# Decoder with S5 scan, latent attention, mixed attention heads, gated MLPs

A Trainium2 kernel in Tile, and a series of changes to it. Each change is traced through the code, then its result is given.

The kernel keeps activations as 16 chunks of 128 features in `X` and streams weights that are split into high and low parts, so that three matmuls give near-fp32 products. Inside `block1`, the generator `s5` runs a state-space layer over 8 chunks in 16 steps: `bu` projects two 32-channel blocks into `ps`, `table` builds rotation tables, `tensor_tensor_scan` runs the decay, and matmuls with `C` form the output. Generators such as `s5`, `weights` and the attention heads are resumed by `pump` when the modelled clocks `self.t`, `V.clk`, `H.clk` and `G.clk`, or a condition that the generator yields, allow it. Those clocks only choose the order in which instructions are emitted. The order between engines on the chip comes from semaphores that the tile framework derives from the reads and writes of each tile.

## The inputs

The reference program's inputs, by name, type and shape:

~~~text
x: float32 [1, 256, 2048]
meta_tokens: float32 [16, 2048]
mix_norm: float32 [1, 2048]
w_in: float32 [1, 2048, 1856]
lam_re: float32 [1, 64, 64]
lam_im: float32 [1, 64, 64]
log_dt: float32 [1, 64]
b_re: float32 [1, 64, 64, 16]
b_im: float32 [1, 64, 64, 16]
c_re: float32 [1, 64, 16, 64]
c_im: float32 [1, 64, 16, 64]
d_skip: float32 [1, 1024]
w_glu: float32 [1, 1024, 1024]
b_glu: float32 [1, 1024]
q_a_norm: float32 [1, 512]
w_q_b: float32 [1, 512, 1536]
kv_a_norm: float32 [1, 256]
w_kv_b: float32 [1, 256, 2048]
out_norm_ssm: float32 [1, 1024]
out_norm_attn: float32 [1, 1024]
w_out: float32 [1, 2048, 2048]
ffn_norm: float32 [1, 2048]
w_up: float32 [1, 2048, 11008]
conv_w: float32 [1, 3, 5504]
conv_b: float32 [1, 5504]
w_down: float32 [1, 5504, 2048]
final_norm: float32 [2048]
norm_mix_pre_2: float32 [2, 2048]
norm_mix_post_2: float32 [2, 2048]
norm_mlp_pre_2: float32 [2, 2048]
norm_mlp_post_2: float32 [2, 2048]
w_in_2: float32 [2, 2048, 5904]
w_out_2: float32 [2, 2048, 2048]
nsa_pe_k_2: float32 [2, 32, 128]
nsa_pe_v_2: float32 [2, 32, 128]
nsa_cmp_k1_2: float32 [2, 4096, 256]
nsa_cmp_k2_2: float32 [2, 256, 128]
nsa_cmp_v1_2: float32 [2, 4096, 256]
nsa_cmp_v2_2: float32 [2, 256, 128]
fox_forget_bias_2: float32 [2, 4]
diff_lambda_2: float32 [2, 4, 64]
diff_norm_2: float32 [2, 128]
mlp_w_up_2: float32 [2, 2048, 11264]
mlp_conv_w_2: float32 [2, 3, 11264]
mlp_conv_b_2: float32 [2, 11264]
mlp_w_down_2: float32 [2, 5632, 2048]
~~~

## The kernel

This version passes the check below. Parts that the changes do not touch are left out, as marked.

~~~python
import math
from collections import deque
from contextlib import ExitStack
import numpy as np
import concourse.bass as bass
import concourse.tile as tile
from concourse import mybir
import concourse._compat as _compat
def _quiet(msg, *args, **kwargs):
    kwargs.pop("level", None)
_compat.warn_once_per_call_stack = _quiet
_compat.log.warn_once_per_call_stack = _quiet
F32 = mybir.dt.float32
F32R = mybir.dt.float32r
AF = mybir.ActivationFunctionType
OP = mybir.AluOpType
AX = mybir.AxisListType
PSUM = bass.MemoryType.PSUM
EPS = 1e-6
NEG = -1e30
D = 2048
L = 272
LQ = 258
S = 256
CB = 16
NP1 = 43
NP2 = 44
TWO_PI = 2.0 * math.pi
def _blk(w, ks, cols):
    return np.concatenate([w[k * 128:(k + 1) * 128, cols] for k in ks], axis=1)
def _tiles(*ts):
    return np.concatenate([np.arange(t * 128, t * 128 + 128) for t in ts])
# ... lines 33 to 65 left out
def _down(w, n):
    out = [w[k * 128:(k + 1) * 128] for k in range(n - 4)]
    for j in range(4):
        out.append(_blk(w, range(n - 4, n), np.arange(j * 512, j * 512 + 512)))
    return out
A_SEQ = [0, 3, 1, 2]
# ... lines 72 to 75 left out
    def group(cols):
        for h in range(4):
            u = _blk(w, range(4 * h, 4 * h + 4), cols)
            if u.shape[1] < 2048:
                u = np.concatenate([u, np.zeros((128, 2048 - u.shape[1]), np.float32)], axis=1)
            out.append(u)
# ... lines 82 to 103 left out
def _cols(v):
    return np.ascontiguousarray(np.asarray(v, np.float32).reshape(-1, 128).T)
def _tables(pos, half, theta_pow, rows):
    f = np.float32
    inv = theta_pow
    ang = pos.astype(f)[:, None] * inv.astype(f)[None, :]
    return np.cos(ang).T.astype(f), np.sin(ang).T.astype(f)
def _consts1():
# ... lines 112 to 115 left out
    C = np.concatenate([cos] * 4, 0)
    Sn = np.concatenate([sin] * 4, 0)
    R = np.zeros((128, 128), f)
# ... lines 119 to 133 left out
def _consts2():
# ... lines 135 to 163 left out
    for name, rot, blocks in (("A", 32, (0,)), ("D", 16, (0, 64))):
# ... lines 165 to 167 left out
        C = np.ones((128, S), f)
        Sn = np.zeros((128, S), f)
        R = np.zeros((128, 128), f)
# ... lines 171 to 184 left out
def layout(i):
    i = {k: np.asarray(v) for k, v in i.items()}
    f = np.float32
    A = {}
# ... lines 189 to 232 left out
    def __init__(self, k, eng, fixed, per):
        self.k, self.eng, self.fixed, self.per = k, eng, fixed, per
        self.clk = 0.0
    def __getattr__(self, name):
        f = getattr(self.eng, name)
        def call(out, *a, **kw):
            n = 1
            for d in out.shape[1:]:
                n *= d
            self.clk = max(self.clk, self.k.t) + self.fixed + self.per * n
            return f(out, *a, **kw)
        return call
class _Side:
    def __init__(self, gen):
        self.gen, self.ready, self.done = gen, 0.0, False
class Kern:
    NRAW = 5
    NQ = 8
    def __init__(self, ctx, tc, A, out, parts, taps):
# ... lines 252 to 271 left out
        self.X = p.tile([128, 16, L], F32, name="X")
        self.xp = self.pool("xp")
        self.xh, self.xl = [None] * 16, [None] * 16
        self.ident = p.tile([128, 128], F32, name="ident")
        self.ones = p.tile([128, 2], F32, name="ones")
        self.mhalf = p.tile([128, 4], F32, name="mhalf")
# ... lines 278 to 283 left out
        self.P2 = [pp.tile([128, 2, 512], F32, name="ps%d" % b) for b in range(4)]
        self.B = [self.P2[b // 2][:, b % 2] for b in range(8)]
    def pool(self, name, bufs=1, st=None, **kw):
        return (st or self.ctx).enter_context(self.tc.tile_pool(name=name, bufs=bufs, reuse_waits="tile", **kw))
    def slot(self, name, c, dt=F32R):
        pool = self.xp if name[0] == "x" else self.yp
        return pool.tile([128, L], dt, name="%s%d" % (name, c))
    def newx(self, c):
        self.xh[c], self.xl[c] = self.slot("xh", c), self.slot("xl", c)
        return self.xh[c], self.xl[c]
    def tap(self, name, ap):
        if name in self.taps:
            self.nc.gpsimd.dma_start(self.taps[name], ap)
    def pump(self):
        for s in list(self.sides):
            while not s.done and self._ok(s):
                self._step(s)
        self.sides = [s for s in self.sides if not s.done]
    def _ok(self, s):
        if callable(s.ready):
            return s.ready()
        lag = self.t + 2500
        return s.ready <= self.t and self.V.clk <= lag and self.H.clk <= lag
    def _step(self, s):
        try:
            r = next(s.gen)
            s.ready = r if callable(r) else self.t + (r or 0.0)
        except StopIteration:
            s.done = True
    def side(self, gen):
        s = _Side(gen)
        self.sides.append(s)
        return s
    def run_until(self, cond):
        while not cond():
            self.pump()
            if not cond():
                self.t += 100
    def after(self, *engines, extra=150):
        return max([e.clk for e in engines]) + extra - self.t
    def mm(self, out, lhsT, rhs, start=True, stop=True, n=None, **kw):
        n = n or out.shape[-1]
        c = max(107.0, n / 2.4) * (4 if lhsT.dtype == F32 else 1)
        self.t += c
        self.nc.tensor.matmul(out, lhsT, rhs, start=start, stop=stop, skip_group_check=True, **kw)
    def tr(self, out, in_):
        k = in_.shape[0]
        self.t += 109.0
        self.nc.tensor.transpose(out, in_, self.ident[:k, :k])
    def load_ahead(self, upto):
        while self.nl < min(upto, 2 * len(self.units)):
# ... lines 335 to 337 left out
            r = self.wraw.tile([128, 1024], F32, name="wr")
# ... lines 339 to 341 left out
    def split(self):
# ... lines 343 to 348 left out
        h = self.wh.tile([128, 512], F32R, name="wh")
        l = self.wl.tile([128, 512], F32R, name="wl")
# ... lines 351 to 359 left out
    def next(self):
        while self.ns < self.np + self.NQ - 1 and self.split():
            pass
        self.np += 1
        h, l, at = self.ready.popleft()
        self.t = max(self.t, at)
        return h, l
    def mm3(self, acc, wh, wl, xh, xl, start, stop):
        nc = self.nc
        n = acc.shape[-1]
        self.t += 3 * max(107.0, n / 2.4)
        nc.tensor.matmul(acc, wh, xh, start=start, stop=False, skip_group_check=True)
        nc.tensor.matmul(acc, wl, xh, start=False, stop=False, skip_group_check=True)
        nc.tensor.matmul(acc, wh, xl, start=False, stop=stop, skip_group_check=True)
    def acc4(self, b, n):
        if n > 256:
            return [self.B[b + a][:, :n] for a in range(4)]
        return [self.B[b + a // 2][:, (a % 2) * 256:(a % 2) * 256 + n] for a in range(4)]
# ... lines 378 to 403 left out
    def m2(self, b, xh, xl, f, pre=None):
# ... lines 405 to 411 left out
        return acc
    def split_act(self, hi, lo, src, gain):
        if gain is None:
            self.H.activation(hi, src, AF.Copy)
            self.V.tensor_tensor(lo, src, hi.bitcast(F32), OP.subtract)
        else:
            self.H.activation(hi, src, AF.Copy, scale=gain)
            self.V.scalar_tensor_tensor(lo, src, gain, hi.bitcast(F32), OP.mult, OP.subtract)
    def square(self, acc, src, first, eng=None):
        if first:
            self.H.activation(acc, src, AF.Square)
        else:
            n = acc.shape[-1]
            sq = self.work.tile([128, L], F32, name="sq")
            self.H.activation(sq[:, :n], src, AF.Square)
            (eng or self.G).tensor_tensor(acc, acc, sq[:, :n], OP.add)
    def stats(self, acc, n, nfeat, bank, rB, r_tok=None):
        nt = -(-n // 128)
        r = r_tok if r_tok is not None else self.small.tile([128, 4], F32, name="rtok")
        ms = self.small.tile([128, 4], F32, name="ms")
# ... lines 432 to 443 left out
    def now(self, gen):
        s = _Side(gen)
        while not s.done:
            self._step(s)
            if not s.done and not callable(s.ready):
                self.t = max(self.t, s.ready)
    def start(self):
        nc = self.nc
        nc.vector.memset(self.ones, 1.0)
        nc.vector.memset(self.mhalf, -0.5)
    def block1(self):
        nc, A = self.nc, self.A
        V, G, H = self.V, self.G, self.H
        self.g1 = self.keep.tile([128, 86], F32, name="g1")
# ... lines 458 to 473 left out
        s5p = sp.tile([128, 96], F32, name="s5p")
        nc.gpsimd.dma_start(s5p, A["s5"])
        c1 = sp.tile([128, 1488], F32, name="c1")
# ... lines 477 to 484 left out
        kpe = sp.tile([128, L], F32, name="kpe")
        rB = sp.tile([128, L], F32, name="rB1")
        acc0 = self.work.tile([128, L], F32, name="acc")
        def chunk(c):
            xc = self.X[:, c]
            self.split_act(*self.newx(c), xc, gn["mix"][:, c:c + 1])
            self.square(acc0, xc, c == 0)
        state = dict(u=0, s5=0, c=0)
        def pre(i):
            while state["c"] < min(16, 2 * i + 4):
                chunk(state["c"])
                state["c"] += 1
# ... lines 497 to 499 left out
        def banks():
            tg[0] ^= 1
            return [self.B[2 * tg[0]], self.B[2 * tg[0] + 1]]
# ... lines 503 to 506 left out
        def first_evac(acc):
            yield from self.stats(acc0, L, D, self.B[7], rB)
            for a in range(2):
                V.tensor_tensor(two_(u[a]), two(acc[a]), two(rB), OP.mult)
            state["u"] = 2
# ... lines 512 to 522 left out
        accq = self.work.tile([128, L], F32, name="acc")
        qa_ = [(self.slot("yh", 8 + c), self.slot("yl", 8 + c)) for c in range(4)]
        qah = lambda c: (qa_[c][0][:, :LQ], qa_[c][1][:, :LQ])
        for t in range(0, 4, 2):
            acc = [b[:, :LQ] for b in banks()]
            self.pair(acc, 16, xs258)
            for a in range(2):
                raw = self.work.tile([128, L], F32, name="ra")[:, :LQ]
# ... lines 531 to 533 left out
        rqB = sp.tile([128, L], F32, name="rqB")
        rkB = sp.tile([128, L], F32, name="rkB")
        rkt = sp.tile([128, 4], F32, name="rkt")
        sq_ = self.side(self.stats(accq[:, :LQ], LQ, 512, self.B[7], rqB))
        acck = self.work.tile([128, L], F32, name="acc")
# ... lines 539 to 542 left out
        for a in range(2):
            raw = self.work.tile([128, L], F32, name="ra")
# ... lines 545 to 557 left out
        def rope(dst, n, c0):
# ... lines 559 to 561 left out
            a = self.work.tile([128, L], F32, name="ra")[:, :n]
# ... lines 563 to 602 left out
        accb = self.work.tile([128, L], F32, name="acc")[:, :LQ]
        self.mla(sp, cc, qn, qpe, kn, kpe, vv, yh, yl, accb, gn["oattn"])
        rbB = sp.tile([128, L], F32, name="rbB")
# ... lines 606 to 610 left out
        for t in range(0, 16, 2):
# ... lines 612 to 615 left out
            for a in range(2):
                tmp = self.work.tile([128, L], F32, name="ra")[:, :LQ]
# ... lines 618 to 621 left out
        acca = self.work.tile([128, L], F32, name="acc")[:, :LQ]
        def gsplit(c):
            a, b = self.newx(c)
            H.activation(ysm[c], ysm[c], AF.Gelu_apprx_tanh)
            self.split_act(a[:, :LQ], b[:, :LQ], ysm[c][:, 14:L], None)
        state["c"] = 0
        def gpre(i):
            while state["c"] < min(8, i + 3):
                gsplit(state["c"])
                state["c"] += 1
        for gq in range(2):
            acc = self.s4(4 * gq, range(8), lambda k: (self.xh[k][:, :LQ], self.xl[k][:, :LQ]), LQ, gpre if gq == 0 else None)
            for a in range(4):
                j = 4 * gq + a
                sg = self.work.tile([128, L], F32, name="ra")[:, :LQ]
                H.activation(sg, acc[a], AF.Sigmoid, bias=gn["bglu"][:, j:j + 1])
                ya = self.work.tile([128, L], F32, name="ra")[:, :LQ]
# ... lines 639 to 643 left out
        raB = sp.tile([128, L], F32, name="rqB")
        sa_ = self.side(self.stats(acca, LQ, 1024, self.B[7], raB))
        accf = self.work.tile([128, L], F32, name="acc")[:, :LQ]
        for t in range(0, 16, 2):
# ... lines 648 to 651 left out
            for a in range(2):
                c = t + a
                tmp = self.work.tile([128, L], F32, name="ra")[:, :LQ]
# ... lines 655 to 664 left out
        hh = fp.tile([128, NP1, S], F32, name="hh")
        cw = fp.tile([128, NP1, 4], F32, name="cw1")
        nc.gpsimd.dma_start(cw, A["cw1"].rearrange("p (a b) -> p a b", b=4))
        rfB = fp.tile([128, L], F32, name="rfB")
        sf_ = self.side(self.stats(accf, LQ, D, self.B[7], rfB))
        xf = lambda k, a: (self.xh[k][:, 2 * a:LQ], self.xl[k][:, 2 * a:LQ])
        for j in range(NP1):
# ... lines 672 to 676 left out
            gt = fp2.tile([128, LQ], F32, name="gt")
            V.tensor_tensor(gt, acc[0], rfB[:, :LQ], OP.mult)
            vt = fp2.tile([128, S], F32, name="vt")
            V.tensor_tensor(vt, acc[1], rfB[:, 2:LQ], OP.mult)
            cv = self.conv(fp2, gt, cw[:, j], "cv")
            sg = fp2.tile([128, S], F32, name="sg")
# ... lines 683 to 685 left out
        accx = self.work.tile([128, L], F32, name="acc")[:, :S]
        rxB = self.work.tile([128, L], F32, name="rP")
        def ev1(c, ps):
            xc = self.X[:, c, CB:L]
            V.tensor_tensor(xc, xc, ps, OP.add)
            self.square(accx, xc, c == 0, V)
        self.down_tail(fp2, hh, NP1, ev1)
        self.now(self.stats(accx, S, D, self.B[0], rxB))
        def upd(c):
            xc = self.X[:, c, CB:L]
            V.scalar_tensor_tensor(xc, xc, gn["fin"][:, c:c + 1], rxB[:, :S], OP.mult, OP.mult)
        ff.close()
        return upd
    def conv(self, pool, u, w, name):
        V = self.V
        n = u.shape[-1] - 2
        cv = pool.tile([128, S], F32, name=name)
# ... lines 703 to 706 left out
    def hsplit(self, pool, hh, k):
        a = pool.tile([128, S], F32R, name="hhh", bufs=5)
        b = pool.tile([128, S], F32R, name="hhl", bufs=5)
        self.split_act(a, b, hh[:, k], None)
        return a, b
# ... lines 712 to 724 left out
    def down_tail(self, pool, hh, n, evac):
# ... lines 726 to 728 left out
        for j in range(4):
            for i in range(4):
# ... lines 731 to 733 left out
                for a in range(4):
                    c = slice(a * 128, a * 128 + 128)
                    self.mm3(acc[4 * j + a], h[:, c], l[:, c], *xs[i], False, i == 3)
            for a in range(4):
                evac(4 * j + a, acc[4 * j + a])
    def s5(self, sp, sp2, s5p, cc, u, ys, gn, state):
        V, G, H, nc = self.V, self.G, self.H, self.nc
        J = L // 2
        prm = sp.tile([128, 16, 32], F32, name="s5prm")
        P = [prm[:, a] for a in range(16)]
        lre, lim, ldt = s5p[:, 0:32], s5p[:, 32:64], s5p[:, 64:96]
        dt, r, th, n, sn, cs, t0, t1, fre, fim, fr, r2, gre, gim, lr, li = P
        e = self.small.tile([128, 2], F32, name="e")
        V.memset(e, math.e)
        eb = e[:, 0:1].to_broadcast([128, 32])
        G.tensor_tensor(dt, eb, ldt, OP.pow)
        V.tensor_tensor(t0, lre, dt, OP.mult)
        V.tensor_tensor(th, lim, dt, OP.mult)
        G.tensor_tensor(r, eb, t0, OP.pow)
        V.tensor_tensor(r2, r, r, OP.mult)
        M = 12582912.0
        V.tensor_scalar(n, th, 1.0 / TWO_PI, M, OP.mult, OP.add)
# ... lines 756 to 759 left out
        for c in (c1, c2, c3):
            V.scalar_tensor_tensor(th, n, -c, th, OP.mult, OP.add)
        V.tensor_scalar(fr, th, 1.0 / TWO_PI, None, OP.mult)
        sc = 6.283185
        V.tensor_scalar(fr, fr, 0.5, -0.5, OP.min, OP.max)
        H.activation(t0, fr, AF.Sin, scale=0.5 * sc)
        H.activation(sn, fr, AF.Sin, scale=sc)
        V.tensor_tensor(t0, t0, t0, OP.mult)
        V.tensor_scalar(cs, t0, -2.0, 1.0, OP.mult, OP.add)
# ... lines 769 to 775 left out
        def cmul(ore, oim, are, aim, bre, bim):
            V.tensor_tensor(t0, are, bre, OP.mult)
            V.tensor_tensor(t1, aim, bim, OP.mult)
            V.tensor_tensor(ore, t0, t1, OP.subtract)
            V.tensor_tensor(t0, are, bim, OP.mult)
            V.tensor_tensor(t1, aim, bre, OP.mult)
            V.tensor_tensor(oim, t0, t1, OP.add)
# ... lines 783 to 785 left out
        cmul(gre, gim, fre, fim, lr, li)
        V.tensor_scalar(fr, fr, 2.0, None, OP.mult)
        V.tensor_scalar(n, fr, M, M, OP.add, OP.subtract)
        V.tensor_tensor(fr, fr, n, OP.subtract)
        yield 0
        m0 = [sp.tile([128, 128], F32, name="s5m%d" % i) for i in range(2)]
# ... lines 792 to 794 left out
        def weights():
            b4 = lambda ap: ap.rearrange("p (j c) -> p j c", j=4)
            for ct in range(8):
                yield lambda: ct <= state["s5"] + 1
                bc = sp.tile([128, 4, 128], F32, name="bc")
                nc.gpsimd.dma_start(bc, self.A["bc"][ct].rearrange("p (a n) -> p a n", a=4))
                fb = lambda f: f[:, 4 * ct:4 * ct + 4][:, :, None].to_broadcast([128, 4, 32])
                sm = sp.tile([128, 2, 4, 2, 32], F32, name="s5sm")
                tm = sp.tile([128, 128], F32, name="s5tm")
                C = sp2.tile([128, 4, 128], F32, name="s5C")
                yield 2500
                H.activation(C[:, 0], bc[:, 2], AF.Copy)
                H.activation(C[:, 1], bc[:, 3], AF.Copy, scale=-1.0)
                for par, (a, b) in enumerate(((gre, gim), (fre, fim))):
                    for ri, (f0, f1, op) in enumerate(((a, b, OP.subtract), (b, a, OP.add))):
                        o = sm[:, ri, :, par]
                        G.tensor_tensor(o, b4(bc[:, 0]), fb(f0), OP.mult)
                        G.tensor_tensor(b4(tm), b4(bc[:, 1]), fb(f1), OP.mult)
                        G.tensor_tensor(o, o, b4(tm), op)
                    yield lambda: G.clk <= self.t + 3000
                for ri, (f0, f1, op) in enumerate(((lr, li, OP.add), (li, lr, OP.subtract))):
                    o = b4(C[:, 2 + ri])
                    G.tensor_tensor(o, b4(bc[:, 2]), fb(f0), OP.mult)
                    G.tensor_tensor(b4(tm), b4(C[:, 1]), fb(f1), OP.mult)
                    if ri == 0:
                        G.tensor_tensor(o, o, b4(tm), OP.add)
                    else:
                        G.tensor_tensor(o, b4(tm), o, OP.subtract)
                yield self.after(G)
                bank = self.B[7]
                BT = sp2.tile([128, 2, 2, 128], F32, name="s5B")
                for ri in range(2):
                    for h in range(2):
                        self.tr(bank[:, 256 * ri + 128 * h:256 * ri + 128 * h + 128], sm[:, ri, 2 * h:2 * h + 2].rearrange("p j r c -> p (j r c)"))
                H.activation(BT.rearrange("p a b n -> p (a b n)"), bank, AF.Copy)
                yield self.after(H)
                for ri in range(2):
                    for j in range(4):
                        rows = slice(32 * j, 32 * j + 32)
                        self.mm(bank[rows, 0:32], sm[:, ri, j, 1], C[:, ri, rows], ri == 0, ri == 1, tile_position=(0, 32 * j))
                        self.t -= 300
                m = m0[ct % 2]
                for j in range(4):
                    rows = slice(32 * j, 32 * j + 32)
                    V.tensor_copy(m[rows, rows], bank[rows, 0:32])
                wts[ct] = (BT, C, m)
                yield 0
        def table(s):
            T = sp2.tile([128, 2, L], F32, name="T")
            a = sp.tile([128, L], F32, name="tba")
            n = sp.tile([128, L], F32, name="tbn")
            for i in range(2):
                p = 4 * (s // 2) + s % 2 + 2 * i
                H.activation(a[:, J * i:J * i + J], cc["iota"][:, :J], AF.Copy, scale=fr[:, p:p + 1])
            V.clk = max(V.clk, H.clk)
            V.tensor_scalar(n, a, M, M, OP.add, OP.subtract)
            V.tensor_tensor(a, a, n, OP.subtract)
            H.clk = max(V.clk, H.clk)
            H.activation(n, a, AF.Sin, scale=0.5 * sc)
            H.activation(T[:, 1], a, AF.Sin, scale=sc)
            H.activation(n, n, AF.Square)
            H.activation(T[:, 0], n, AF.Identity, scale=-2.0, bias=1.0)
            return T
        ps = self.P2[2]
        Es = {}
        def load(ct):
            Es[ct] = []
            for b in range(2):
                E = sp2.tile([128, J], F32, name="s5e%d" % b)
                for i in range(2):
                    for par in range(2):
                        nc.scalar.dma_start(E[64 * i + 32 * par:64 * i + 32 * par + 32], u[ct][64 * b + 32 * i:64 * b + 32 * i + 32, J * par:J * par + J])
                Es[ct].append(E)
        def bu(s):
            BT = wts[s // 2][0]
            rows = slice(64 * (s % 2), 64 * (s % 2) + 64)
            for ri in range(2):
                for b in range(2):
                    self.mm(ps[:, ri, J * b:J * b + J], BT[rows, ri, b], Es[s // 2][b][rows])
        self.side(weights())
        T = table(0)
        h4 = {}
        for s in range(16):
            ct = s // 2
            if s == 0:
                yield lambda: state["u"] > 0
# ... lines 881 to 885 left out
            Ab = sp.tile([128, 2, 2, L], F32, name="s5ab")
            V.tensor_tensor(Ab[:, 0], ps[:, :, :L], T, OP.mult)
            V.tensor_tensor(Ab[:, 1], ps[:, :, :L], T[:, 1::-1], OP.mult)
            w_ = self.after(V, extra=0)
            if s % 2 == 0 and ct < 7 and state["u"] > ct + 1:
                load(ct + 1)
            W = sp.tile([128, 2, L], F32, name="s5wr")
            V.tensor_tensor(W[:, 0], Ab[:, 0, 0], Ab[:, 0, 1], OP.add)
            V.tensor_tensor(W[:, 1], Ab[:, 1, 0], Ab[:, 1, 1], OP.subtract)
            yield w_
            if s < 15:
                if (s + 1) // 2 not in Es:
                    yield lambda: state["u"] > (s + 1) // 2
                    load((s + 1) // 2)
                    yield 2500
                yield lambda: (s + 1) // 2 in wts
                bu(s + 1)
            sr = sp2.tile([128, 2, L], F32, name="s5s")
            for i in range(2):
                p = 4 * ct + s % 2 + 2 * i
                rb = r2[:, p:p + 1].to_broadcast([128, J])
                for ri in range(2):
                    c = slice(J * i, J * i + J)
                    V.tensor_tensor_scan(sr[:, ri, c], rb, W[:, ri, c], 0.0, OP.mult, OP.add)
            Tn = table(s + 1) if s < 15 else None
            yield lambda: G.clk <= self.t + 3000
            G.clk = max(G.clk, V.clk)
            Pb = sp.tile([128, 2, 2, L], F32, name="s5pb")
            G.tensor_tensor(Pb[:, 0], sr, T, OP.mult)
            G.tensor_tensor(Pb[:, 1], sr, T[:, 1::-1], OP.mult)
            b = s % 2
            h4[b] = [self.slot("yl", 2 * b + r_, F32) for r_ in range(2)]
            G.tensor_tensor(h4[b][0], Pb[:, 0, 0], Pb[:, 0, 1], OP.add)
            G.tensor_tensor(h4[b][1], Pb[:, 1, 0], Pb[:, 1, 1], OP.subtract)
            T = Tn
            if b == 1:
                yield self.after(G)
                BT, C, m = wts[ct]
                bank = self.B[6]
                self.mm(bank[:, 0:J], m, u[ct][:, 0:J], True, False)
                for o, wi, n_ in ((0, 2, J - 1), (J, 0, J)):
                    for ri in range(2):
                        for j in range(4):
                            rows = slice(32 * j, 32 * j + 32)
                            src = h4[j % 2][ri][:, J * (j // 2):J * (j // 2) + n_]
                            self.mm(bank[rows, o + J - n_:o + J], C[:, wi + ri, rows], src, False, ri == 1, tile_position=(0, 32 * j))
                            self.t -= 320
                yield 500
                ys[ct] = self.slot("yl", 4, F32) if ct == 0 else self.slot("yh", ct - 1, F32)
                yv = ys[ct].rearrange("p (j r) -> p j r", r=2)
                for par in range(2):
                    V.scalar_tensor_tensor(yv[:, :, par], u[ct][:, J * par:J * par + J], gn["dsk"][:, ct:ct + 1],
                                           bank[:, J * par:J * par + J], OP.mult, OP.add)
                state["s5"] = ct + 1
    def mla(self, sp, cc, qn, qpe, kn, kpe, vv, yh, yl, accb, gain):
        V, G, H, nc = self.V, self.G, self.H, self.nc
        scale = 1.0 / math.sqrt(192.0)
        BIG = 3.0e38
        pm = sp.tile([128, 16], F32, name="pmt")
        lane = []
        for i in range(2):
# ... lines 947 to 949 left out
            f = sp.tile([128, 8], F32, name="msm%d" % i)
# ... lines 951 to 962 left out
        V.tensor_copy(zz[64:128, :, 1], qpe[64:128, :, 0:2])
        V.tensor_copy(km.rearrange("p (h k) -> p h k", h=8), kpe[:, None, 0:16].to_broadcast([128, 8, 16]))
        bank = self.B[0]
        self.mm(bank[:16, 0:128], qm, k8, True, False)
        self.mm(bank[:16, 0:128], zq, km, False, True)
        V.tensor_tensor_reduce(z, bank[:16, 0:128], cc["mm"][:16], -scale, BIG, OP.add, OP.min, s[:, 0:1])
        H.activation(z, z, AF.Exp, bias=s[:, 0:1], scale=-1.0, accum_out=s[:, 1:2])
        V.reciprocal(s[:, 2:3], s[:, 1:2])
# ... lines 971 to 974 left out
        def head(h, ln):
            a, b = ln["b"]
            za, zb, sm, pt0, pt1, pt2 = ln["za"], ln["zb"], ln["sm"], ln["pt0"], ln["pt1"], ln["pt2"]
            half = slice(64 * (h % 2), 64 * (h % 2) + 64)
            ap = h // 2
            q0, q1 = slice(2, 130), slice(130, 258)
            self.mm(a[:, 0:144], qn[h][:, q0], kn[h][:, 0:144], True, False)
            self.mm(a[:, 0:144], qpe[half, ap, q0], kpe[half, 0:144], False, True)
            self.mm(a[:, 144:416], qn[h][:, q1], kn[h], True, False)
            self.mm(a[:, 144:416], qpe[half, ap, q1], kpe[half], False, True)
            V.tensor_tensor_reduce(za, a[:, 0:144], cc["mask"][:, 0:144], -scale, BIG, OP.add, OP.min, sm[:, 0:1])
            H.activation(za, za, AF.Exp, bias=sm[:, 0:1], scale=-1.0, accum_out=sm[:, 2:3])
            V.tensor_tensor_reduce(zb, a[:, 144:416], cc["mask"][:, 144:416], -scale, BIG, OP.add, OP.min, sm[:, 1:2])
            H.activation(zb, zb, AF.Exp, bias=sm[:, 1:2], scale=-1.0, accum_out=sm[:, 3:4])
            yield self.after(V, H)
# ... lines 990 to 998 left out
            V.tensor_copy(pt0[:16, 0:2], pm[:16, 2 * h:2 * h + 2])
            H.activation(pt0[:, 2:258], b[:, 0:256], AF.Copy)
            V.tensor_copy(pt1[:, 128:256], b[:, 256:384])
            V.tensor_copy(pt1[:16, 0:128], a[:16, 0:128])
            H.activation(pt2[:16], a[:16, 128:256], AF.Copy)
            yield self.after(V, H)
            hs = slice(128 * h, 128 * h + 128)
            O = a[:, 0:LQ]
            self.mm(O, vv[:, 0, hs], pt0, True, False)
# ... lines 1008 to 1013 left out
        def lanes(i):
            for h in range(i, 8, 2):
                yield from head(h, lane[i])
        ss = [self.side(lanes(0)), self.side(lanes(1))]
        self.run_until(lambda: all(s.done for s in ss))
    def layer(self, l, upd, last):
        nc, A = self.nc, self.A
        V, G, H = self.V, self.G, self.H
# ... lines 1022 to 1024 left out
        S_ = S
        acc = self.work.tile([128, L], F32, name="acc")[:, :S]
        prog = dict(c=0)
        def prep(gain, accx):
            def f(c):
                if upd_[0]:
                    upd_[0](c)
                xc = self.X[:, c, CB:L]
                a, b = self.newx(c)
                self.split_act(a[:, :S], b[:, :S], xc, gain[:, c:c + 1])
                self.square(accx, xc, c == 0)
            return f
        def pre_of(f):
            prog["c"] = 0
            def pre(i):
                while prog["c"] < min(16, i + 3):
                    f(prog["c"])
                    prog["c"] += 1
            return pre
# ... lines 1044 to 1047 left out
        yh = yp.tile([128, 12, S], F32R, name="yh2")
        yl = yp.tile([128, 12, S], F32R, name="yl2")
        def ys(k, a=0):
            if 8 <= k < 12:
                return self.xl[k - 8][:, :S], self.xl[k - 4][:, :S]
            k = k if k < 8 else k - 4
            return yh[:, k], yl[:, k]
        c2t = yp.tile([128, A["c2"].shape[1]], F32, name="c2t")
        nc.gpsimd.dma_start(c2t, A["c2"])
        self.c2 = lambda n: c2t[:, C2[n][0]:C2[n][1]]
        self.tb = yp.tile([128, 32, 32], F32, name="tb")
        self.pc = yp.tile([128, 8, 32], F32, name="pc")
# ... lines 1060 to 1066 left out
        a2 = sp.tile([128, 836], F32, name="a2t")
        nc.gpsimd.dma_start(a2, A["a2"][l])
        rB = sp.tile([128, S], F32, name="rB2")
        rt = sp.tile([128, 4], F32, name="rt2")
        E = dict(l=l, a2=a2, ys=ys, dn=dn)
        tg = [1]
        def bk():
            tg[0] ^= 1
            return 2 * tg[0]
        sides = {}
        q = sp2.tile([128, 4, S], F32, name="q")
        qr = sp2.tile([128, 4, S], F32, name="k")
        aux = sp.tile([128, 4, S], F32, name="aux")
        accs = self.s4(bk(), range(16), xs, S, pre)
        def first(accs):
            yield from self.stats(acc, S, D, self.B[7], rB, rt)
            for a in range(4):
                V.tensor_tensor(q[:, a], accs[a], rB, OP.mult)
            yield from self.rope(qr, q, 4, "A")
# ... lines 1086 to 1092 left out
        vsw = sp2.tile([128, 2, 512], F32, name="v")
# ... lines 1094 to 1098 left out
        def proj(scale):
            q = sp2.tile([128, 4, S], F32, name="q")
            k = sp2.tile([128, 4, S], F32, name="k")
            v = sp2.tile([128, 2, 512], F32, name="v")
# ... lines 1103 to 1139 left out
        accm = self.work.tile([128, L], F32, name="acc")[:, :S]
        def evm(c, ps):
            mixed[c] = self.slot("xh", c, F32)[:, :S]
            H.activation(mixed[c], ps, AF.Copy)
            self.square(accm, ps, c == 0, V)
# ... lines 1145 to 1157 left out
        rmB = self.work.tile([128, L], F32, name="rP")[:, :S]
        self.now(self.stats(accm, S, D, self.B[0], rmB))
        def upd2(c):
            xc = self.X[:, c, CB:L]
            t = self.work.tile([128, L], F32, name="ra")[:, :S]
            V.scalar_tensor_tensor(t, mixed[c], g_mixp[:, c:c + 1], rmB, OP.mult, OP.mult)
            V.tensor_tensor(xc, xc, t, OP.add)
        upd_[0] = upd2
        st.close()
        accf = self.work.tile([128, L], F32, name="acc")[:, :S]
# ... lines 1168 to 1175 left out
        hh = fp.tile([128, NP2, S], F32, name="hh2")
        cw = fp.tile([128, 2 * NP2, 4], F32, name="cw2")
        nc.gpsimd.dma_start(cw, A["cw2"][l].rearrange("p (a b) -> p a b", b=4))
        rfB = fp.tile([128, S], F32, name="rfB2")
        pads = [fp.tile([128, LQ], F32, name="pad%d" % i) for i in range(4)]
# ... lines 1181 to 1202 left out
        accy = self.work.tile([128, L], F32, name="acc")[:, :S]
        ryB = self.work.tile([128, L], F32, name="rP")[:, :S]
        def evy(c, ps):
            yo[c] = self.slot("xh", c, F32)[:, :S]
            H.activation(yo[c], ps, AF.Copy)
            self.square(accy, ps, c == 0, V)
        self.down_tail(fp2, hh, NP2, evy)
        self.now(self.stats(accy, S, D, self.B[0], ryB))
        def upd3(c):
            xc = self.X[:, c, CB:L]
            t = self.work.tile([128, L], F32, name="ra")[:, :S]
            V.scalar_tensor_tensor(t, yo[c], g_mlpp[:, c:c + 1], ryB, OP.mult, OP.mult)
            (V if c % 2 == 0 or not last else G).tensor_tensor(xc, xc, t, OP.add)
        ff.close()
        return upd3
    def rope(self, dst, src, n, kind):
        V, G = self.V, self.G
        c2 = self.c2
        bc = lambda ap: ap[:, None, :].to_broadcast([128, 2, S])
        yield self.after(V)
        for i in range(0, n, 2):
            b = yield from self.take(1)
            ps = self.B[b[0]]
            self.mm(ps, c2("R" + kind), src[:, i:i + 2])
            t = self.sp.tile([128, 2, S], F32, name="rt")
            V.tensor_tensor(t, ps.rearrange("p (a n) -> p a n", a=2), bc(c2("sin" + kind)), OP.mult)
            G.tensor_tensor(dst[:, i:i + 2], src[:, i:i + 2], bc(c2("cos" + kind)), OP.mult)
            self.free += b
            yield 600
            V.tensor_tensor(dst[:, i:i + 2], dst[:, i:i + 2], t, OP.add)
            yield 300
    def take(self, n):
        while len(self.free) < n:
            yield 200
        b, self.free = self.free[:n], self.free[n:]
        return b
    def gates(self, E, vsw):
        V, H = self.V, self.H
        sp = self.sp
        gt = sp.tile([128, 2, 12], F32, name="gt2")
# ... lines 1243 to 1246 left out
        x = sp.tile([128, 2, 4], F32, name="fx")
        a = sp.tile([128, 2, 4], F32, name="fa")
        V.tensor_tensor(x, vsw[:, :, 268:272], E["a2"][:, None, 0:4].to_broadcast([128, 2, 4]), OP.add)
        H.activation(a, x, AF.Abs)
        H.activation(a, a, AF.Exp, scale=-1.0)
# ... lines 1252 to 1254 left out
    def compress(self, E, aux):
# ... lines 1256 to 1258 left out
        hT = [sp.tile([128, 2, n], F32, name="hidT%d" % n) for n in (16, 128)]
        for w in range(2):
            pe = a2[:, 260 + 32 * w:292 + 32 * w]
            src = aux[:, w]
            for i0 in (0, 16):
                V.tensor_tensor(tb[:, i0:i0 + 16, 0:15], src[:, i0:i0 + 240].rearrange("p (c i) -> p i c", i=16),
                                pe[:, i0:i0 + 16][:, :, None].to_broadcast([128, 16, 15]), OP.add)
            b = yield from self.take(1)
            ps = self.B[b[0]]
            yield self.after(V)
            nq = deque([self.cmp_load(l, w, 0), self.cmp_load(l, w, 1)])
            yield 2500
            for u in range(16):
                wt = nq.popleft()
                for gq in range(2):
                    g4 = 2 * (u % 2) + gq
                    self.mm(ps[32 * g4:32 * g4 + 32, 0:256], tb[:, 2 * u + gq], wt[:, gq], u < 2, u >= 14, tile_position=(0, 32 * g4))
                    self.t -= 310
                if u < 14:
                    nq.append(self.cmp_load(l, w, u + 2))
                if u % 2:
                    yield 2500
            hp = sp.tile([128, 256], F32, name="hidp")
            H.activation(hp, ps[:, 0:256], AF.Copy)
            yield self.after(H)
            for m in range(2):
# ... lines 1285 to 1294 left out
        kc = sp.tile([128, 16], F32, name="kcT")
        vc = sp.tile([128, 128], F32, name="vcr")
# ... lines 1297 to 1304 left out
    def cmp_load(self, l, w, u):
        t = self.sp2.tile([128, 2, 256], F32, name="cmpw")
        self.nc.gpsimd.dma_start(t, self.A["cmpw"][32 * l + 16 * w + u].rearrange("p (a n) -> p a n", a=2))
        return t
    def probs(self, bank, q, k, z, sm, scale, mul=None, bias=None):
        V, H = self.V, self.H
        BIG = 3.0e38
        for t in range(2):
            o = bank[:, 0:128] if t == 0 else bank[:, 128:384]
            n = 128 * (t + 1)
            self.mm(o, q[:, 128 * t:128 * t + 128], k[:, 0:n], True, bias is None)
            if bias is not None:
                self.mm(o, bias[0], bias[1][:, 0:n], False, True)
        M = self.c2("M")
# ... lines 1319 to 1323 left out
        V.reciprocal(sm[:, 4:6], sm[:, 2:4])
        if mul is not None:
            V.tensor_tensor(sm[:, 4:6], sm[:, 4:6], mul, OP.mult)
    def normalize(self, z, sm):
        V = self.V
        V.tensor_scalar(z[:, 0:128], z[:, 0:128], sm[:, 4:5], None, OP.mult)
        V.tensor_scalar(z[:, 128:384], z[:, 128:384], sm[:, 5:6], None, OP.mult)
    def turn(self, bank, z, pt, mask=None):
        for i in range(3):
            self.tr(bank[:, 128 * i:128 * i + 128], z[:, 128 * i:128 * i + 128])
        if mask is None:
            self.H.activation(pt, bank[:, 0:384], AF.Copy)
        else:
            self.V.tensor_tensor(pt, bank[:, 0:384], mask, OP.mult)
    def pv(self, O, v0, v1, pt, start, stop):
        self.mm(O, v0, pt[:, 0:256], start, False)
        self.mm(O[:, 128:256], v1, pt[:, 256:384], False, stop)
    def mix_a(self, E, q, qr, aux, vsw, sides):
        V, G, H = self.V, self.G, self.H
# ... lines 1343 to 1346 left out
        def cmp():
# ... lines 1348 to 1354 left out
            z = sp.tile([128, 8, 16], F32, name="cz")
            m = sp.tile([128, 8], F32, name="cmx")
            V.scalar_tensor_tensor(z, ps[:, 0:128].rearrange("p (a n) -> p a n", n=16), scale,
                                   c2("cm").rearrange("p (a n) -> p a n", n=16), OP.mult, OP.add)
            V.tensor_reduce(m, z, AX.X, OP.max)
            V.tensor_tensor(z, z, m[:, :, None].to_broadcast([128, 8, 16]), OP.subtract)
            H.activation(z, z, AF.Exp)
            yield self.after(H)
# ... lines 1363 to 1366 left out
            pc = self.pc
            V.tensor_tensor(pc[:, :, 0:16], z, m[:, :, None].to_broadcast([128, 8, 16]), OP.mult)
            yield self.after(V)
            ptc = sp.tile([128, 256], F32, name="hidp")
            for t in range(2):
                self.tr(ps[:, 128 + 128 * t:256 + 128 * t], pc[:, 4 * t:4 * t + 4].rearrange("p h c -> p (h c)"))
            H.activation(ptc, ps[:, 128:384], AF.Copy)
            self.free += b
            done["c"] = ptc
        def heads(hs):
            yield lambda: sides["rk"].done
            for h in hs:
# ... lines 1379 to 1381 left out
                for i in range(2):
                    z = self.lp.tile([128, 384], F32, name="z", bufs=3)
                    sm = self.lp.tile([128, 8], F32, name="sm", bufs=8)
# ... lines 1385 to 1387 left out
                    pt = self.lp.tile([128, 384], F32, name="pt")
# ... lines 1389 to 1392 left out
                O = ps[:, 0:256]
                rows = slice(32 * h, 32 * h + 32)
                self.mm(O, E["vc"][rows], done["c"][rows], True, False)
                self.pv(O, vsw[:, 0, 0:128], vsw[:, 1, 0:128], pts[0], False, False)
                self.pv(O, vsw[:, 0, 128:256], vsw[:, 1, 128:256], pts[1], False, True)
# ... lines 1398 to 1401 left out
    def mix_c(self, E, q, k, v):
        V, H = self.V, self.H
        ready = {}
        def cums():
# ... lines 1406 to 1411 left out
            cu = self.sp.tile([128, 256], F32, name="cum")
# ... lines 1413 to 1416 left out
        def heads(hs):
            yield lambda: "c" in ready
            for h in hs:
                b = yield from self.take(1)
                ps = self.B[b[0]]
                z = self.lp.tile([128, 384], F32, name="z", bufs=3)
                sm = self.lp.tile([128, 8], F32, name="sm", bufs=8)
                yield from self.probs(ps, q[:, h], k[:, h], z, sm, 1.0, None,
                                      (self.ident[:4, h:h + 1].to_broadcast([4, 128]), ready["c"][:4]))
                self.normalize(z, sm)
                yield self.after(V)
                pt = self.lp.tile([128, 384], F32, name="pt")
                self.turn(ps, z, pt)
                yield self.after(H)
                O = ps[:, 0:256]
                c = slice(128 * h, 128 * h + 128)
                self.pv(O, v[:, 0, c], v[:, 1, c], pt, True, True)
                self.split_act(*E["ys"](8 + h), O, None)
# ... lines 1435 to 1437 left out
    def mix_b(self, E, q, k, v):
        V, H = self.V, self.H
        def heads(hs):
            for h in hs:
                b = yield from self.take(1)
                ps = self.B[b[0]]
                z = self.lp.tile([128, 384], F32, name="z", bufs=3)
                e = self.lp.tile([128, 384], F32, name="pt")
# ... lines 1446 to 1448 left out
                H.activation(e, e, AF.Exp, scale=-1.0)
                H.activation(e, e, AF.Ln, bias=1.0)
                yield self.after(H)
                V.scalar_tensor_tensor(e, ps[:, 0:384], 0.0, e, OP.max, OP.add)
                V.tensor_tensor_scan(z, self.c2("pat"), e, 0.0, OP.mult, OP.add)
                V.tensor_tensor(e, ps[:, 0:384], z, OP.subtract)
                H.clk = max(H.clk, V.clk)
                H.activation(z[:, 127::-1], e[:, 0:128], AF.Exp)
                H.activation(z[:, 383:127:-1], e[:, 128:384], AF.Exp)
                yield self.after(H)
                pt = self.lp.tile([128, 384], F32, name="pt")
                self.turn(ps, z, pt, self.c2("T01"))
                yield self.after(V)
                O = ps[:, 0:256]
                c = slice(128 * h, 128 * h + 128)
                self.pv(O, v[:, 0, c], v[:, 1, c], pt, True, True)
                self.split_act(*E["ys"](4 + h), O, None)
# ... lines 1466 to 1468 left out
    def mix_d(self, E, q, k, v, ok):
        V, G, H = self.V, self.G, self.H
# ... lines 1471 to 1474 left out
        sc = sp.tile([128, 8], F32, name="lam")
        t = sp.tile([128, 64], F32, name="cz")
# ... lines 1477 to 1483 left out
        def heads(hs):
            yield ok
            for h in hs:
                b = yield from self.take(2)
                zs, sms = [], []
                for i in range(2):
                    z = self.lp.tile([128, 384], F32, name=("z", "pt")[i], bufs=3 + i)
                    sm = self.lp.tile([128, 8], F32, name="sm", bufs=8)
                    r = slice(64 * i, 64 * i + 64)
                    yield from self.probs(self.B[b[i]], q[r, h], k[r, h], z, sm, scale)
                    zs.append(z)
                    sms.append(sm)
                V.tensor_tensor(sms[1][:, 4:6], sms[1][:, 4:6], nlam.to_broadcast([128, 2]), OP.mult)
                self.normalize(zs[1], sms[1])
                for a, (lo, hi) in enumerate(((0, 128), (128, 384))):
                    V.scalar_tensor_tensor(zs[0][:, lo:hi], zs[0][:, lo:hi], sms[0][:, 4 + a:5 + a], zs[1][:, lo:hi], OP.mult, OP.add)
                yield self.after(V)
                pt = self.lp.tile([128, 384], F32, name="pt")
                self.turn(self.B[b[0]], zs[0], pt)
                yield self.after(H)
                O = self.B[b[1]]
                c = slice(128 * h, 128 * h + 128)
                self.mm(O[:, 0:128], pt[:, 0:128], v[:, 0, c])
                self.mm(O[:, 128:256], pt[:, 128:256], v[:, 0, c], True, False)
                self.mm(O[:, 128:256], pt[:, 256:384], v[:, 1, c], False, True)
                sm = self.lp.tile([128, 8], F32, name="sm", bufs=8)
# ... lines 1510 to 1526 left out
    def block2(self, parts, upd):
        nc, A = self.nc, self.A
        self.g2 = []
        for l in range(2):
            self.g2.append(self.keep.tile([128, 65], F32, name="g2_%d" % l))
            nc.gpsimd.dma_start(self.g2[l], A["g2"][l])
        for l in range(2):
            if "l%d" % l in parts:
                upd = self.layer(l, upd, l == 1 or "l1" not in parts)
        outv = self.out.rearrange("p (c n) -> p c n", c=16)
        for c in range(16):
# ... lines 1538 to 1553 left out
_OUTS = [((128, 16 * S), "float32")]
def kernel(**inputs):
# ... lines 1556 to 1560 left out
    A = {n[3:-5]: nc.dram_tensor(n, a.shape, mybir.dt.from_np(a.dtype), kind="ExternalInput").ap() for n, a in arrays.items()}
    out = nc.dram_tensor("out_0_dram", _OUTS[0][0], F32, kind="ExternalOutput").ap()
# ... lines 1563 to 1568 left out
~~~

## The check

Each version is built for the chip and then run in the instruction-level simulator with its race detector on. The run must end, and the outputs must be finite and agree with the reference within bounds. A version can fail by a data race (a PSUM bank conflict among them), a semaphore race, a deadlock, NaN or inf, wrong values, a read of memory that it has not written, or a refusal by the build. The simulator fills memory that was never written with NaN and refuses most reads of bytes that still belong to an earlier tile. Tile gives a tile its slot at its first write; tiles of one tag take their slots in the order in which the code first writes them, while other ready work may be reordered; a deadlock over slots is found when the kernel is built.

## Change 1, to the kernel above

~~~diff
--- before.py
+++ after.py
@@ -844,8 +844,7 @@
             a = sp.tile([128, L], F32, name="tba")
             n = sp.tile([128, L], F32, name="tbn")
             for i in range(2):
-                p = 4 * (s // 2) + s % 2 + 2 * i
-                H.activation(a[:, J * i:J * i + J], cc["iota"][:, :J], AF.Copy, scale=fr[:, p:p + 1])
+                H.activation(a[:, J * i:J * i + J], cc["iota"][:, :J], AF.Copy, scale=fr[:, 2 * s + i:2 * s + i + 1])
             V.clk = max(V.clk, H.clk)
             V.tensor_scalar(n, a, M, M, OP.add, OP.subtract)
             V.tensor_tensor(a, a, n, OP.subtract)
~~~

The change makes `table(s)` scale `iota` by column `2 * s + i` of `fr` for half `i`, in place of column `4 * (s // 2) + s % 2 + 2 * i`. Two things are to be checked: whether half `i` of `T` turns by the angle of the state block that `bu(s)` puts in that half of `ps`, and whether that column matches the `r2` column scanned over the same half.

`load` puts channels from `64 * b + 32 * i` of `u[ct]` into rows from `64 * i` of `E`, and `bu(s)` multiplies rows from `64 * (s % 2)` of `Es[s // 2][b]` into half `b` of `ps`. Half `i` therefore holds block `2 * i + s % 2`: blocks 0 and 2 at even `s`, 1 and 3 at odd `s`. In the 32-column parameters, `fb` reads columns `4 * ct` to `4 * ct + 3` as blocks 0 to 3. Column `2 * s + i` is block `2 * (s % 2) + i`: 0 and 1 at even `s`, 2 and 3 at odd `s`. So half 1 of an even step turns block 2 by block 1's angle, and half 0 of an odd step turns block 1 by block 2's.

The scan still takes `r2[:, p:p + 1]` with `p = 4 * ct + s % 2 + 2 * i`, the block really held there. `T` enters in `Ab` before the scan and in `Pb` after it, so a state carried over k columns keeps k turns of the table's angle, and only k = 0 cancels. In 16 of the 32 block scans, decay and angle belong to different blocks, and `ys` receives wrong values.

Verdict: it gives wrong values.

Result: the version gave wrong values.

~~~text
output 0 (1, 256, 2048): relative error 5.042e-02 (under 2e-2 is asked for); farthest at (0, 194, 125): -10.208330154418945 for -49.78142166137695
~~~

## Change 2, to the kernel above

~~~diff
--- before.py
+++ after.py
@@ -909,7 +909,6 @@
                     V.tensor_tensor_scan(sr[:, ri, c], rb, W[:, ri, c], 0.0, OP.mult, OP.add)
             Tn = table(s + 1) if s < 15 else None
             yield lambda: G.clk <= self.t + 3000
-            G.clk = max(G.clk, V.clk)
             Pb = sp.tile([128, 2, 2, L], F32, name="s5pb")
             G.tensor_tensor(Pb[:, 0], sr, T, OP.mult)
             G.tensor_tensor(Pb[:, 1], sr, T[:, 1::-1], OP.mult)
@@ -929,7 +928,6 @@
                             rows = slice(32 * j, 32 * j + 32)
                             src = h4[j % 2][ri][:, J * (j // 2):J * (j // 2) + n_]
                             self.mm(bank[rows, o + J - n_:o + J], C[:, wi + ri, rows], src, False, ri == 1, tile_position=(0, 32 * j))
-                            self.t -= 320
                 yield 500
                 ys[ct] = self.slot("yl", 4, F32) if ct == 0 else self.slot("yh", ct - 1, F32)
                 yv = ys[ct].rearrange("p (j r) -> p j r", r=2)
~~~

The change removes from `s5` the line raising `G.clk` to `V.clk` before the `Pb` products and the `self.t -= 320` after each output matmul. Two things are to be checked: whether the `Pb` products are ordered after the scans that write `sr` by something other than `G.clk`, and whether the emission order under the altered clocks lets tiles of every shared tag get their slots.

Four `V.tensor_tensor_scan` calls, two halves times two `ri`, write `sr`, and `G.tensor_tensor(Pb[:, 0], sr, T, OP.mult)` and its sibling read all of it on another engine. The framework sees those writes and reads of one tile and makes the products wait on a semaphore for the scans. `G.clk` is a modelled time that only the emitting program tests, so the order does not rest on it.

Without `self.t -= 320`, the 16 output matmuls of a chunk advance `self.t` by 5120 more, which moves only the moments at which sides resume. `T`, `s5ab`, `s5wr`, `s5s` and `s5pb` are written by `s5` alone, in fixed order. An `h4[b]` tile of step `s` follows the one of step `s - 2`, whose matmul reads were emitted by the end of step `s - 1`.

`s5C` and `s5B` cross between two sides, under counts rather than clocks: `yield lambda: ct <= state["s5"] + 1` holds chunk `ct` until chunk `ct - 2` has emitted its last reads, and `(s + 1) // 2 in wts` holds `bu`. These slot waits look back to work already emitted.

Verdict: it passes the check.

Result: the version passed the check.

## Change 3, to the kernel above

~~~diff
--- before.py
+++ after.py
@@ -902,8 +902,7 @@
                 bu(s + 1)
             sr = sp2.tile([128, 2, L], F32, name="s5s")
             for i in range(2):
-                p = 4 * ct + s % 2 + 2 * i
-                rb = r2[:, p:p + 1].to_broadcast([128, J])
+                rb = r2[:, 2 * s + i:2 * s + i + 1].to_broadcast([128, J])
                 for ri in range(2):
                     c = slice(J * i, J * i + J)
                     V.tensor_tensor_scan(sr[:, ri, c], rb, W[:, ri, c], 0.0, OP.mult, OP.add)
~~~

The change makes the scan in `s5` take its decay `rb` from column `2 * s + i` of `r2`, in place of column `4 * ct + s % 2 + 2 * i`. Two things are to be checked: whether that column belongs to the state block held in half `i` of `W`, and whether it equals the `fr` column from which `table(s)` builds the same half of `T`.

`bu(s)` reads rows from `64 * (s % 2)` of `BT` and of `Es[s // 2][b]` and writes half `b` of `ps`. Rows from `64 * i` of `E` hold channels from `64 * b + 32 * i`, which is block `2 * b + i`, so half `i` of `ps`, and of `W` made from it, is block `2 * i + s % 2`. Columns `4 * ct` to `4 * ct + 3` of the parameters are blocks 0 to 3, as `fb` uses them. The new column `2 * s + i` equals `4 * ct + 2 * (s % 2) + i`. At even `s` the halves hold blocks 0 and 2 but decay as 0 and 1; at odd `s` they hold 1 and 3 but decay as 2 and 3.

`table(s)` still scales `iota` by `fr` column `4 * (s // 2) + s % 2 + 2 * i`, the block that the half holds. In half 1 of every even step and half 0 of every odd step, the angle is therefore right and the decay is another block's. Every carried term of those 16 of 32 block recurrences has the wrong magnitude. Nothing faults; blocks 1 and 2 of each chunk feed wrong states to the output matmuls.

Verdict: it gives wrong values.

Result: the version gave wrong values.

~~~text
output 0 (1, 256, 2048): relative error 6.490e-02 (under 2e-2 is asked for); farthest at (0, 200, 1823): -6.793251991271973 for -47.07030487060547
~~~

## Change 4, to the kernel above

~~~diff
--- before.py
+++ after.py
@@ -844,8 +844,7 @@
             a = sp.tile([128, L], F32, name="tba")
             n = sp.tile([128, L], F32, name="tbn")
             for i in range(2):
-                p = 4 * (s // 2) + s % 2 + 2 * i
-                H.activation(a[:, J * i:J * i + J], cc["iota"][:, :J], AF.Copy, scale=fr[:, p:p + 1])
+                H.activation(a[:, J * i:J * i + J], cc["iota"][:, :J], AF.Copy, scale=fr[:, 2 * s + i:2 * s + i + 1])
             V.clk = max(V.clk, H.clk)
             V.tensor_scalar(n, a, M, M, OP.add, OP.subtract)
             V.tensor_tensor(a, a, n, OP.subtract)
@@ -858,19 +857,18 @@
         ps = self.P2[2]
         Es = {}
         def load(ct):
-            Es[ct] = []
             for b in range(2):
                 E = sp2.tile([128, J], F32, name="s5e%d" % b)
                 for i in range(2):
                     for par in range(2):
                         nc.scalar.dma_start(E[64 * i + 32 * par:64 * i + 32 * par + 32], u[ct][64 * b + 32 * i:64 * b + 32 * i + 32, J * par:J * par + J])
-                Es[ct].append(E)
+                Es[2 * ct + b] = E
         def bu(s):
             BT = wts[s // 2][0]
-            rows = slice(64 * (s % 2), 64 * (s % 2) + 64)
-            for ri in range(2):
-                for b in range(2):
-                    self.mm(ps[:, ri, J * b:J * b + J], BT[rows, ri, b], Es[s // 2][b][rows])
+            for i in range(2):
+                rows = slice(64 * i, 64 * i + 64)
+                for ri in range(2):
+                    self.mm(ps[:, ri, J * i:J * i + J], BT[rows, ri, s % 2], Es[s][rows])
         self.side(weights())
         T = table(0)
         h4 = {}
@@ -894,7 +892,7 @@
             V.tensor_tensor(W[:, 1], Ab[:, 1, 0], Ab[:, 1, 1], OP.subtract)
             yield w_
             if s < 15:
-                if (s + 1) // 2 not in Es:
+                if (s + 1) not in Es:
                     yield lambda: state["u"] > (s + 1) // 2
                     load((s + 1) // 2)
                     yield 2500
@@ -902,8 +900,7 @@
                 bu(s + 1)
             sr = sp2.tile([128, 2, L], F32, name="s5s")
             for i in range(2):
-                p = 4 * ct + s % 2 + 2 * i
-                rb = r2[:, p:p + 1].to_broadcast([128, J])
+                rb = r2[:, 2 * s + i:2 * s + i + 1].to_broadcast([128, J])
                 for ri in range(2):
                     c = slice(J * i, J * i + J)
                     V.tensor_tensor_scan(sr[:, ri, c], rb, W[:, ri, c], 0.0, OP.mult, OP.add)
@@ -927,7 +924,7 @@
                     for ri in range(2):
                         for j in range(4):
                             rows = slice(32 * j, 32 * j + 32)
-                            src = h4[j % 2][ri][:, J * (j // 2):J * (j // 2) + n_]
+                            src = h4[j // 2][ri][:, J * (j % 2):J * (j % 2) + n_]
                             self.mm(bank[rows, o + J - n_:o + J], C[:, wi + ri, rows], src, False, ri == 1, tile_position=(0, 32 * j))
                             self.t -= 320
                 yield 500
~~~

The change regroups the `s5` steps so that step `s` handles adjacent state blocks, re-indexing `table`, `Es`, `bu`, the scan's `r2` column and the `h4` reads. Two things are to be checked: whether `BT`, `Es`, `fr`, `r2` and `h4` all name block `2 * (s % 2) + i` for half `i`, and whether every `Es[s]` is loaded and still holds its slot when `bu(s)` reads it.

`BT` keeps blocks `2 * h` and `2 * h + 1` in rows 0–63 and 64–127, and `E` does the same, so rows from `64 * i` with `s % 2` give block `2 * (s % 2) + i`. Columns `2 * s + i` of `fr` and `r2` name that block, and `h4[j // 2]` at half `j % 2` is block `j`. All five agree.

`load(ct)` sets keys `2 * ct` and `2 * ct + 1`, which the test on `s + 1` looks up. An early `load(ct + 1)` meets one unread tile, in `s5e1`, where the old indexing left both tags half unread. Slots suffice.

`bu` decides. For `ri = 0` it writes `ps[:, 0, 0:136]` from stationary rows 0–63 and, two matmuls later, `ps[:, 0, 136:272]` from rows 64–127. `ps` is `P2[2]`, 512 floats per `ri`, so both land in bank 4 on all partitions. The Trainium skill's "PSUM — Partial Sum Buffer" says that different row tiles may not access one bank at the same time and that software must synchronise them. No wait stands between these two matmuls: a race.

Verdict: it fails with a data race.

Result: the version failed with a data race.

~~~text
PsumBankConflict: PSUM bank conflict (core 0): PE WRITE(ps2_87) and the earlier PE WRITE(ps2_87) both use PSUM bank 4, partitions 0-31, and nothing orders them: the earlier instruction is PE instruction #319 and engine PE is only synchronized with PE instructions through #286. PSUM collision: two Tensor Engine matmuls from different row tiles (stationary operands at SBUF partitions 0 and 64, tiling mode 64x128) write the same PSUM bank quadrant (partitions 0-127 and 0-127) without ordering. The PE array runs different row tiles of one tiling mode concurrently; on trn2 this is NRT error 1004 (PSUM_COLLISION) at 4 or more fp32 columns per matmul and silently wrong sums at 1-2 columns. Order the two with a semaphore wait, or put them on different banks. (neuron-cc's scheduler fences such pairs, in a pass concourse does not run; Tile serializes the accesses to each PSUM bank.)
[cut]
~~~

## Change 5, to the kernel above

~~~diff
--- before.py
+++ after.py
@@ -927,7 +927,7 @@
                     for ri in range(2):
                         for j in range(4):
                             rows = slice(32 * j, 32 * j + 32)
-                            src = h4[j % 2][ri][:, J * (j // 2):J * (j // 2) + n_]
+                            src = h4[j // 2][ri][:, J * (j % 2):J * (j % 2) + n_]
                             self.mm(bank[rows, o + J - n_:o + J], C[:, wi + ri, rows], src, False, ri == 1, tile_position=(0, 32 * j))
                             self.t -= 320
                 yield 500
~~~

The change makes the output matmuls in `s5` read block `j` from `h4[j // 2]` at half `j % 2`, in place of `h4[j % 2]` at half `j // 2`. Two things are to be checked: whether that tile and half hold the state block to which `C[:, wi + ri, rows]` belongs, and whether the `J - 1` columns read for `o = 0` are that block's preceding states.

`bu(s)` puts block `2 * b + s % 2` into half `b` of `ps`, since it reads rows from `64 * (s % 2)` of `BT` and of `Es[s // 2][b]`. The scan and `Pb` keep the halves, and `h4[b]` is stored with `b = s % 2`. So `h4[0]` holds blocks 0 and 2, and `h4[1]` holds blocks 1 and 3. The new read, `h4[j // 2]` at half `j % 2`, returns block `2 * (j % 2) + j // 2`: 0, 2, 1, 3 for `j` = 0 to 3. `C[:, wi + ri, rows]` with `rows` from `32 * j` belongs to block `j`: for `wi = 2` those columns are scaled through `b4` and `fb` by block `j`'s parameters, and for `wi = 0` they are copied from the same columns of `bc`. Blocks 1 and 2 are multiplied by each other's states.

For `o = 0`, `n_` is `J - 1`: columns 0 to 134 of the half go to bank columns 1 to 135, so each output takes the state one column earlier. That shift still holds, but for `j` = 1 and 2 the preceding state is the other block's. The bounds and the set of tiles read are unchanged, so nothing faults; 64 of the 128 rows of every `ys[ct]` carry wrong sums.

Verdict: it gives wrong values.

Result: the version gave wrong values.

~~~text
output 0 (1, 256, 2048): relative error 9.554e-02 (under 2e-2 is asked for); farthest at (0, 123, 607): 52.81849670410156 for 11.366781234741211
~~~
